# A change to a kernel

A Trainium2 kernel in Tile. Each change is traced through the code before it is run; then its result is given, and at the end why.

## The inputs

From the reference program:

~~~python
D_MODEL = 1024
BATCH = 1
SEQ = 512
DEPTH = 1
DEC_BATCH = 8
DEC_SEQ = 1
PAST_LEN = 4096
PAGE_SIZE = 128
HEAD_DIM = 64
N_HEADS_A = 16
N_KV_A = 2
GROUP_A = N_HEADS_A // N_KV_A
WINDOW_A = 128
DILATED_PAIRS = ((128, 1), (512, 4), (2048, 16))
N_GROUPS_B = 3
HEADS_PER_GROUP_B = 4
SPAN = 128
BLOCK = 128
D_FF = ((8 * D_MODEL + 2) // 3 + 255) // 256 * 256
ROPE_THETA = 10000.0
NORM_EPS = 1e-6
NEG_INF = -1e30
Q_A_WIDTH = N_HEADS_A * HEAD_DIM
KV_A_WIDTH = N_KV_A * HEAD_DIM
B_WIDTH = N_GROUPS_B * HEADS_PER_GROUP_B * HEAD_DIM
OUT_B_WIDTH = HEADS_PER_GROUP_B * HEAD_DIM
N_IN = Q_A_WIDTH + 2 * KV_A_WIDTH + 3 * B_WIDTH + 2 * D_MODEL
kernel_name = "gated_swa_sink_dilated_hybrid_step"
_drawn_inputs = setup_inputs
def setup_inputs(seed: int = 0) -> dict:
    key = jax.random.key(seed)
    ks = jax.random.split(key, 16)
    f32 = jnp.float32
    la = min(WINDOW_A, PAST_LEN)
    lb = [min(w, PAST_LEN) for (w, _) in DILATED_PAIRS]
    nrm = jax.random.normal
    return {
        "x_prompt": nrm(ks[0], (BATCH, SEQ, D_MODEL), f32),
        "x_sample": nrm(ks[1], (DEC_BATCH, DEC_SEQ, D_MODEL), f32),
        "cache_a_kv": nrm(ks[2], (DEPTH, DEC_BATCH, la, 2, N_KV_A, HEAD_DIM), f32),
        "cache_b1_kv": nrm(ks[3], (DEPTH, DEC_BATCH, lb[0], 2, HEADS_PER_GROUP_B, HEAD_DIM), f32),
        "cache_b2_kv": nrm(ks[4], (DEPTH, DEC_BATCH, lb[1], 2, HEADS_PER_GROUP_B, HEAD_DIM), f32),
        "cache_b3_kv": nrm(ks[5], (DEPTH, DEC_BATCH, lb[2], 2, HEADS_PER_GROUP_B, HEAD_DIM), f32),
        "norm1_g": 1.0 + 0.02 * nrm(ks[6], (DEPTH, D_MODEL), f32),
        "w_in": nrm(ks[7], (DEPTH, D_MODEL, N_IN), f32) * D_MODEL ** -0.5,
        "sinks": 0.5 * nrm(ks[8], (DEPTH, N_HEADS_A), f32),
        "w_pa": nrm(ks[9], (DEPTH, Q_A_WIDTH, D_MODEL), f32) * Q_A_WIDTH ** -0.5,
        "w_pb": nrm(ks[10], (DEPTH, OUT_B_WIDTH, D_MODEL), f32) * OUT_B_WIDTH ** -0.5,
        "w_o": nrm(ks[11], (DEPTH, D_MODEL, D_MODEL), f32) * D_MODEL ** -0.5,
        "norm2_g": 1.0 + 0.02 * nrm(ks[12], (DEPTH, D_MODEL), f32),
        "w_gu": nrm(ks[13], (DEPTH, D_MODEL, 2 * D_FF), f32) * D_MODEL ** -0.5,
        "w_down": nrm(ks[14], (DEPTH, D_FF, D_MODEL), f32) * D_FF ** -0.5,
        "final_norm_g": 1.0 + 0.02 * nrm(ks[15], (D_MODEL,), f32),
    }
def setup_inputs(seed=0):
    import zlib
    import numpy as np
    out = dict(_drawn_inputs(seed))
    spreads = {}
    factors = {'norm1_g': 2.737, 'sinks': 8.0, 'norm2_g': 3.936, 'final_norm_g': 2.832}
    for name, (base, spread) in spreads.items():
        noise = np.random.default_rng([zlib.crc32(name.encode()), seed]).standard_normal(out[name].shape)
        drawn = base * np.exp(spread * noise) if base else spread * noise
        out[name] = __import__('jax').numpy.asarray(drawn.astype(out[name].dtype))
    for name, factor in factors.items():
        out[name] = (out[name] * factor).astype(out[name].dtype)
    return out
~~~

## The kernel

This version passes the check below. Parts that the changes do not touch are left out, as marked.

~~~python
import math
from contextlib import ExitStack
from itertools import chain
import concourse.bass as bass
import concourse.tile as tile
from concourse import mybir
from concourse.masks import make_identity
F32 = mybir.dt.float32
F32R = mybir.dt.float32r
BF16 = mybir.dt.bfloat16
AF = mybir.ActivationFunctionType
ALU = mybir.AluOpType
AX = mybir.AxisListType
P = 128
D = 1024
NK = 8
NS = 8
NP = 512
# ... lines 19 to 24 stand in the diff
EPS = 1e-6
NEG = -1e30
SC = HD ** -0.5
C_KA, C_VA, C_QB, C_KB, C_VB, C_GA, C_GB = 1024, 1152, 1280, 2048, 2816, 3584, 4608
DIL = (1, 4, 16)
SWAP = [i ^ 1 for i in range(32)]
FB = (0.5, 0.7, 0.6, 1.0, 7.0, 3.0, 1.2)
FA2 = 0.6
FA = 0.6
COPY_FROM = 44
COPY_RATE = (0.2, 0.65)
NWO = 5
WUA = 1
NORM_AT = ((0, 0), (1, 0))
NPTA = 3
NQS = 3
NPA = 4
GAHEAD = 6
TAX = (4, 5)
LATER = 7
XCOPY = ("avav", "aaaa")
SQ = "vavaa"
AFT = (7, 7, 7, 7)
# ... lines 48 to 53 stand in the diff
    nc = tc.nc
    PSUM = bass.MemoryType.PSUM
    caches_b = (cache_b1, cache_b2, cache_b3)
    win = w_in[0]
    root = ExitStack()
    base = root.enter_context(tc.tile_pool(name="base", bufs=1, side="left"))
    wp = root.enter_context(tc.tile_pool(name="wp", bufs=2, side="left"))
    hm = root.enter_context(tc.tile_pool(name="hm", bufs=2, side="left"))
    work = root.enter_context(tc.tile_pool(name="work", bufs=2, side="left"))
    dram = root.enter_context(tc.tile_pool(name="dram", bufs=1, space=bass.MemoryType.DRAM))
    early = ExitStack()
    ep = early.enter_context(tc.tile_pool(name="ep", bufs=1, side="left"))
    apsum = ExitStack()
    mm = root.enter_context(tc.tile_pool(name="mm", bufs=2, space=PSUM))
    ps_s = apsum.enter_context(tc.tile_pool(name="ps_s", bufs=2, space=PSUM))
    ps_t = apsum.enter_context(tc.tile_pool(name="ps_t", bufs=1, space=PSUM))
    ps_o = apsum.enter_context(tc.tile_pool(name="ps_o", bufs=1, space=PSUM))
    ident = base.tile([P, P], F32, name="ident")
    make_identity(nc, ident)
# ... lines 73 to 75 left out
    nc.scalar.activation(nhalf, ones[:, 0:1], AF.Copy, scale=-0.5)
    epst = base.tile([P, 1], F32, name="epst")
    nc.vector.memset(epst, EPS)
    g2 = base.tile([P, NK], F32, name="g2")
    copies = []
    for b in range(NS):
        copies.append((o_sa[0, b, 0:127], cache_a[0, b, 1:128]))
        copies.append((o_sb1[0, b, 0:127], cache_b1[0, b, 1:128]))
        for r in range(0, 511, 256):
            e = min(r + 256, 511)
            copies.append((o_sb2[0, b, r:e], cache_b2[0, b, r + 1:e + 1]))
        for r in range(0, 2047, 512):
            e = min(r + 512, 2047)
            copies.append((o_sb3[0, b, r:e], cache_b3[0, b, r + 1:e + 1]))
    copies.reverse()
    due = [0.0]
    def issue_copy(after, n):
        due[0] += n
        with tc.issue_after(after.ins):
            while due[0] >= 1.0 and copies:
                due[0] -= 1.0
                o, i = copies.pop()
                nc.scalar.dma_start(o.rearrange("r a h d -> r (a h d)"), i.rearrange("r a h d -> r (a h d)"))
    last_load = [None]
    def load_plain(src, kc):
        def go(name):
            raw = wp.tile([P, NK, P], F32, tag="raw", name="raw_" + name, bufs=RAW)
            last_load[0] = nc.sync.dma_start(raw[:, :kc], src.rearrange("(k p) n -> p k n", p=P)).ins
            return raw
        return go
    def load_pa(m):
        def go(name):
            raw = wp.tile([P, NK, P], F32, tag="raw", name="raw_" + name, bufs=RAW)
            for kv in range(2):
                nc.sync.dma_start(raw[64 * kv:64 * kv + 64], wpa_v[kv, :, :, P * m:P * m + P])
            return raw
        return go
    pools = {}
    def split_plain(raws, kc, name, pool=wp, bufs=2):
        raw = raws[0]
        hi = pool.tile([P, NK, P], F32R, tag="whi", name="whi_" + name, bufs=bufs)
        lo = pool.tile([P, NK, P], F32R, tag="wlo", name="wlo_" + name, bufs=bufs)
        a = nc.scalar.activation(hi[:, :kc], raw[:, :kc], AF.Copy)
        nc.vector.tensor_tensor(lo[:, :kc], raw[:, :kc], hi[:, :kc].bitcast(F32), op=ALU.subtract)
# ... lines 120 to 127 stand in the diff
            lo = wp.tile([P, NK, P], F32R, tag="wlo", name="wlo_" + name, bufs=2)
            for h, c0 in enumerate(cols):
                raw = raws[h % len(raws)]
                iv = raw[:, :, c0:c0 + 64].rearrange("p k (h d) -> p k h d", h=2)
                hv = hi[:, :, 64 * h:64 * h + 64].rearrange("p k (d h) -> p k h d", h=2)
                lv = lo[:, :, 64 * h:64 * h + 64].rearrange("p k (d h) -> p k h d", h=2)
                a = nc.scalar.activation(hv, iv, AF.Copy)
                (nc.gpsimd if name in POOLW else nc.vector).tensor_tensor(lv, iv, hv.bitcast(F32), op=ALU.subtract)
            return hi, lo, a
        return go
    RAW = 3
    wpa_v = w_pa[0].rearrange("(k c d) n -> k d c n", k=2, d=HD)
    jobs = []
    def cols_of(src, c0):
        return src[:, c0:c0 + P]
    for i in range(6):
        jobs.append((f"qb{i}", NK, [load_plain(cols_of(win, C_QB + P * i), NK)], split_rope([0, 64])))
    for i in range(6):
        jobs.append((f"kb{i}", NK, [load_plain(cols_of(win, C_KB + P * i), NK)], split_rope([0, 64])))
    for i in range(6):
        jobs.append((f"vb{i}", NK, [load_plain(cols_of(win, C_VB + P * i), NK)], split_plain))
    jobs.append(("ka", NK, [load_plain(cols_of(win, C_KA), NK)], split_rope([0, 64])))
    jobs.append(("va", NK, [load_plain(cols_of(win, C_VA), NK)], split_plain))
    for i in range(4):
        jobs.append((f"qa{2 * i}", NK, [load_plain(cols_of(win, P * i), NK), load_plain(cols_of(win, 512 + P * i), NK)],
                     split_rope([0, 0])))
        jobs.append((f"qa{2 * i + 1}", NK, None, split_rope([64, 64])))
    gate = lambda i: (f"ga{i}", NK, [load_plain(cols_of(win, C_GA + P * i), NK)], split_plain)
    for i in range(4):
        jobs.append(gate(i))
    for i in range(NK):
        jobs.append((f"gb{i}", NK, [load_plain(cols_of(win, C_GB + P * i), NK)], split_plain))
    for i in range(NK):
        jobs.append((f"pb{i}", 2, [load_plain(cols_of(w_pb[0], P * i), 2)], split_plain))
    for i in range(4, GAHEAD):
        jobs.append(gate(i))
    for i in range(NK):
        jobs.append((f"pa{i}", NK, [load_pa(i)], split_plain))
        if i + GAHEAD < NK:
# ... lines 167 to 179 stand in the diff
    def load_to(n):
        while n_load[0] < min(n, len(jobs)):
            name, kc, loads, _ = jobs[n_load[0]]
            raws[n_load[0]] = [ld(f"{name}_{e}") for e, ld in enumerate(loads)] if loads else raws[n_load[0] - 1]
            n_load[0] += 1
    def split_to(n):
        while n_split[0] < min(n, len(jobs)):
            i = n_split[0]
            name, kc, _, sp = jobs[i]
            load_to(i + 2)
            hi, lo, a = sp(raws.pop(i), kc, name)
            issue_copy(a, COPY_RATE[0 if i < COPY_FROM else 1])
            ready[i] = (hi, lo)
            n_split[0] += 1
    def weights(name, ahead=1):
        n = order[name]
        split_to(n + 1)
        load_to(n + 4)
        split_to(n + 1 + ahead)
        return ready.pop(n)
    later = []
    def run_later():
        while later:
            later.pop(0)()
    def project_steps(ps, w, kc, xh, xl, k0=0, first=True, last=True, hs=(0, 1), spans=None):
        hi, lo = w
        sls = [slice(*e) for e in (spans or [SPAN[h] for h in hs])]
        for k in range(kc):
            st, en = first and k == 0, last and k == kc - 1
            for i, sl in enumerate(sls):
                nc.tensor.matmul(ps[i], hi[:, k], xh[:, k0 + k, sl], start=st, stop=False)
                nc.tensor.matmul(ps[i], hi[:, k], xl[:, k0 + k, sl], start=False, stop=False)
            for i, sl in enumerate(sls):
                last_mm[0] = nc.tensor.matmul(ps[i], lo[:, k], xh[:, k0 + k, sl], start=False, stop=en).ins
            if k == min(LATER, kc - 1):
                run_later()
            yield 0.333 * len(hs)
    def project(*a, **k):
        for _ in project_steps(*a, **k):
            pass
# ... lines 220 to 235 left out
    def mm_tile(name):
        t = mm.tile([P, 1024], F32, tag="mm", name=name)
        return t, (t[:, 256:512], t[:, 512:776]), t[:, 256:776]
    h_hi = hm.tile([P, NK, T], F32R, tag="hm", name="h_hi")
    h_lo = hm.tile([P, NK, T], F32R, tag="hm", name="h_lo")
# ... lines 241 to 249 left out
    n1 = n1ctx.enter_context(tc.tile_pool(name="n1", bufs=1, side="right"))
# ... lines 251 to 254 left out
    g1 = n1.tile([P, NK], F32, name="g1")
# ... lines 256 to 271 left out
    def norm_square(j):
        c0, n, _ = blocks[j]
        if SQ[j] == "v":
            sq = n1.tile([P, D], F32, tag="sqv", name=f"sq{j}")
            nc.vector.tensor_tensor_reduce(out=sq[:n], in0=xts[j][:n], in1=xts[j][:n], scale=1.0, scalar=0.0,
                                           op0=ALU.mult, op1=ALU.add, accum_out=st[:n, j:j + 1])
        else:
            sq = n1.tile([P, D], F32, tag="sqa", name=f"sq{j}")
            nc.scalar.activation(sq[:n], xts[j][:n], AF.Square, accum_out=st[:n, j:j + 1])
    def norm_roots():
        nc.vector.tensor_scalar(st[:, 5:10], st[:, 0:5], 1.0 / D, EPS, op0=ALU.mult, op1=ALU.add)
        nc.gpsimd.tensor_tensor(st[:, 10:15], st[:, 5:10], nhalf.to_broadcast([P, 5]), op=ALU.pow)
        for j in range(5):
            n = blocks[j][1]
            dg = n1.tile([P, P], F32, tag="dgx", name=f"dgx{j}", bufs=5)
# ... lines 287 to 293 left out
    def half_x(h):
        sl = slice(256 * h, 256 * h + 256)
# ... lines 296 to 301 left out
        for i in range(4):
# ... lines 303 to 308 left out
            dst = x_t[:, 2 * i:2 * i + 2, sl]
# ... lines 310 to 313 left out
    def sample_x():
# ... lines 315 to 318 left out
        hs = n1.tile([P, NK, NS], F32, name="hs")
# ... lines 320 to 322 left out
    def norm_spread():
        for js in ((0, 1, 2, 3), (4,)):
            c0, c1 = blocks[js[0]][0], blocks[js[-1]][0] + blocks[js[-1]][1]
            bc = bank_of(f"spr{js[0]}")
            for i, j in enumerate(js):
                c, n, _ = blocks[j]
# ... lines 329 to 332 left out
    st = n1.tile([P, 15], F32, name="st")
    nc.vector.memset(st, 1.0)
    gt = mm.tile([P, 1024], F32, tag="mm", name="g1t")
# ... lines 336 to 359 left out
    def rope(ps2, dst, name, blocked=False):
        roped.add(name)
        z = work.tile([P, T], F32, tag="z", name="z_" + name)
        zs = work.tile([P, T], F32, tag="zs", name="zs_" + name)
# ... lines 364 to 366 left out
        nc.vector.tensor_tensor(zs, zs, sin, op=ALU.mult)
# ... lines 368 to 380 left out
            zr = work.tile([P, T], F32, tag="zs", name="zr_" + name)
# ... lines 382 to 391 left out
        tp = ps_t.tile([P, 512], F32, tag="t", name="tt_" + name)
# ... lines 393 to 398 left out
    bw = bmix.enter_context(tc.tile_pool(name="bw", bufs=2, side="right"))
    bs = bmix.enter_context(tc.tile_pool(name="bs", bufs=1, side="right"))
# ... lines 401 to 422 left out
        sl = slice(pr * P, pr * P + P)
# ... lines 424 to 448 left out
        kc = bs.tile([P, 4, 256], F32, tag="kvc", name=f"kc{g}{b0}", bufs=3)
# ... lines 450 to 455 left out
        nc.gpsimd.tensor_tensor(kc, kc, qc, op=ALU.mult)
# ... lines 457 to 483 left out
        tp = ps_t.tile([P, 512], F32, tag="t", name="tps")
# ... lines 485 to 540 left out
        _, pst, ps2 = mm_tile(f"psqb{ch}")
# ... lines 542 to 562 left out
        _, pst, ps2 = mm_tile(f"pskb{ch}")
# ... lines 564 to 572 left out
        _, pst, ps2 = mm_tile(f"psvb{ch}")
# ... lines 574 to 587 left out
        def go():
            tv = to_tokens(z, QORD, "va")
            nc.scalar.activation(va, tv, AF.Copy)
            tv = to_tokens(ka, [384], "ka")
            nc.vector.tensor_copy(nat(ka_l), unperm(tv[:, 0]))
            ts_ = ps_s.tile([P, 512], F32, tag="s", name="vsa")
            nc.tensor.transpose(ts_[:NS, :P], z[:, NP:], ident)
            nc.tensor.transpose(ts_[:NS, P:2 * P], ka[:, NP:], ident)
            nc.vector.tensor_copy(kva_s[:, 1], ts_[:NS, :P])
            nc.vector.tensor_copy(nat(kva_s[:, 0]), unperm(ts_[:NS, P:2 * P]))
            nc.gpsimd.dma_start(o_pa[0, 0, :, 0].rearrange("t h d -> t (h d)"), ka_l)
            nc.gpsimd.dma_start(o_pa[0, 0, :, 1].rearrange("t h d -> t (h d)"), va[:, 3])
            nc.gpsimd.dma_start(o_sa[0, :, 127].rearrange("b a h d -> b a (h d)"), kva_s)
# ... lines 601 to 605 left out
        _, pst, ps2 = mm_tile(f"psga{m}")
# ... lines 607 to 612 left out
        nc.scalar.activation(ta, ta, AF.Tanh, scale=0.5)
# ... lines 614 to 616 left out
        _, pst, ps2 = mm_tile("pska")
# ... lines 618 to 620 left out
        _, pst, ps2 = mm_tile("psva")
# ... lines 622 to 702 left out
    units = [(pr, c) for pr in range(2) for c in range(4)]
# ... lines 704 to 728 left out
    aw = amix.enter_context(tc.tile_pool(name="aw", bufs=2, side="right"))
# ... lines 730 to 756 left out
    def a_scores(qd, j, kv):
        m0 = 128 if j == 0 else 0
        rows = slice(64 * kv, 64 * kv + 64)
        h0 = kv * 8 + qd * 4
# ... lines 761 to 767 left out
        st = aw.tile([P, 6, 4], F32, tag="sta", name=f"sta{qd}{j}{kv}", bufs=3)
        for i2 in range(2):
# ... lines 770 to 775 left out
            for e in range(2):
                i = 2 * i2 + e
                nc.vector.tensor_tensor_reduce(out=p[:, i, m0:], in0=s[:, 256 * e + m0:256 * e + 256], in1=mask_a[:, m0:],
                                               scale=1.0, scalar=NEG, op0=ALU.add, op1=ALU.max, accum_out=st[:, 0, i:i + 1])
# ... lines 780 to 789 left out
    def a_values(qd, j, ps):
        rel = (1,) if j == 0 else (0, 1)
        pts_ = {}
        for r in rel:
            for kv in range(2):
                tp = ps_t.tile([P, 512], F32, tag="t", name=f"ta{qd}{j}{kv}{r}")
# ... lines 796 to 822 left out
    def a_sample():
# ... lines 824 to 833 left out
        for b4 in range(2):
            tp = ps_t.tile([P, 512], F32, tag="t", name=f"tka{b4}")
# ... lines 836 to 866 left out
        tp = ps_t.tile([P, 512], F32, tag="t", name="tpsa")
# ... lines 868 to 880 left out
        for kv in range(2):
            rows = slice(64 * kv, 64 * kv + 64)
            nc.scalar.activation(oa_hi[rows, :, NP:], pov[rows, :, :, kv], AF.Copy)
            nc.vector.tensor_tensor(oa_lo[rows, :, NP:], pov[rows, :, :, kv], oa_hi[rows, :, NP:].bitcast(F32), op=ALU.subtract)
    samp = a_sample()
    prev = None
    for unit in [(qd, j) for qd in range(2) for j in range(4)] + [None]:
        sg_ = both_scores(*unit) if unit else None
        vg_ = a_values(*prev) if prev else None
        ps = None
        while sg_ is not None or vg_ is not None:
            if sg_ is not None:
                done, ps = advance(sg_)
                sg_ = None if done else sg_
            fill(FA)
            if vg_ is not None:
                done, _ = advance(vg_)
                vg_ = None if done else vg_
            fill(FA2)
        prev = (*unit, ps) if unit else None
        next(samp, None)
    for _ in samp:
        pass
    fill(1e9)
    run_later()
    amix.close()
    apsum.close()
    xr = root.enter_context(tc.tile_pool(name="xr", bufs=1, side="right"))
    x2 = xr.tile([P, NK, T], F32, name="x2")
    lps = root.enter_context(tc.tile_pool(name="lps", bufs=4, space=PSUM))
    lw = root.enter_context(tc.tile_pool(name="lw", bufs=2, side="right"))
    nc.sync.dma_start(x2, x_spill)
    mid = ExitStack()
    mp = mid.enter_context(tc.tile_pool(name="mp", bufs=1, side="right"))
    m_hi = mp.tile([P, NK, T], F32R, name="m_hi")
    m_lo = mp.tile([P, NK, T], F32R, name="m_lo")
    for m in range(NK):
        w = weights(f"pa{m}")
        _, pst, ps2 = mm_tile(f"pspa{m}")
        project(pst, w, NK, oa_hi, oa_lo)
        ta = tas.pop(m)
        nc.vector.scalar_tensor_tensor(ta, ta, 1.0, ps2, op0=ALU.add, op1=ALU.mult)
        nc.vector.tensor_tensor(ta, ta, tb[:, m], op=ALU.add)
        nc.scalar.activation(m_hi[:, m], ta, AF.Copy, scale=0.5)
        nc.vector.scalar_tensor_tensor(m_lo[:, m], ta, 0.5, m_hi[:, m].bitcast(F32), op0=ALU.mult, op1=ALU.subtract)
        if m + GAHEAD < NK:
            for _ in gate_a(m + GAHEAD):
# ... lines 928 to 949 stand in the diff
            summed[h] = (a.ins, v.ins)
# ... lines 951 to 1053 stand in the diff
        dst = y_p[0, t0:t0 + P * w].rearrange("(b p) d -> p b d", p=P)
# ... lines 1055 to 1061 stand in the diff
    def emit(js):
        n, w = tok[js[0]][1], len(js)
        st = fin.tile([P, 2, 2], F32, name=f"fst{js[0]}")
        nc.vector.tensor_reduce(out=st[:n, 0, :w], in_=ssq[:n, js[0]:js[0] + w], op=ALU.add, axis=AX.X)
        nc.vector.tensor_scalar(st[:n, 0, :w], st[:n, 0, :w], 1.0 / D, EPS, op0=ALU.mult, op1=ALU.add)
        nc.gpsimd.tensor_tensor(st[:n, 1, :w], st[:n, 0, :w], nhalf[:n].to_broadcast([n, w]), op=ALU.pow)
        dst, src = put(js, st[:, 1], D)
        nc.scalar.dma_start(dst[:, :, 512:], src[:, :, 512:])
    LAST = ((3, 0, P), (4, P, P), (0, 2 * P, NS))
    fpart = fin.tile([P, 9], F32, name="fpart")
# ... lines 1072 to 1128 stand in the diff
        nc.scalar.dma_start(o.rearrange("r a h d -> r (a h d)"), i.rearrange("r a h d -> r (a h d)"))
    root.close()
_INS = ["x_prompt", "x_sample", "cache_a_kv", "cache_b1_kv", "cache_b2_kv", "cache_b3_kv", "norm1_g", "w_in", "sinks",
        "w_pa", "w_pb", "w_o", "norm2_g", "w_gu", "w_down", "final_norm_g"]
_OUTS = [(1, 512, 1024), (8, 1, 1024), (1, 1, 128, 2, 2, 64), (1, 1, 128, 2, 4, 64), (1, 1, 512, 2, 4, 64), (1, 1, 512, 2, 4, 64),
         (1, 8, 128, 2, 2, 64), (1, 8, 128, 2, 4, 64), (1, 8, 512, 2, 4, 64), (1, 8, 2048, 2, 4, 64)]
def _constants():
    import numpy as np
    f = np.float32
    half = HD // 2
    inv = f(1.0) / np.power(10000.0, np.arange(half) / half).astype(f)
    pos = np.concatenate([np.arange(NP, dtype=f), np.full(NS, 4096.0, f)])
    r = np.arange(P) % HD
    ang = (pos[None, :] * inv[r // 2][:, None]).astype(f)
    sgn = np.where(r % 2 == 0, -1.0, 1.0).astype(f)
    cos, sin = np.cos(ang).astype(f), (np.sin(ang) * sgn[:, None]).astype(f)
    q = np.arange(P)[:, None]
    k = np.arange(P)[None, :]
    mask_a = np.concatenate([np.where(k >= q, 0.0, NEG), np.where(k <= q, 0.0, NEG)], 1).astype(f)
    mask_b = np.full((P, 4, 512), NEG, f)
    r2 = np.arange(256)[None, :]
    for c in range(4):
        t = 4 * q + c
        i = q // 32
        key = 128 * np.maximum(i - 1, 0) + r2
        ok = (key <= t) & (key >= t - 128)
        mask_b[:, c, :256] = np.where(ok, 0.0, NEG)
        mask_b[:, c, 256:384] = np.where(k <= q, 0.0, NEG)
        mask_b[:, c, 384:] = np.where((k <= q) & ((q - k) % 4 == 0), 0.0, NEG)
    mask_r = (np.arange(P)[:, None] // 16 == np.arange(NS)[None, :]).astype(f)
    return {"k_cos": cos, "k_sin": sin, "k_mask_a": mask_a, "k_mask_b": mask_b, "k_mask_r": mask_r}
def kernel(**inputs):
    import numpy as np
# ... lines 1162 to 1165 left out
    feeds = {f"in_{n}": np.ascontiguousarray(inputs[n]) for n in _INS}
    feeds.update(_constants())
    for name, a in feeds.items():
        arrays[name] = a
        args.append(nc.dram_tensor(name, a.shape, mybir.dt.from_np(a.dtype), kind="ExternalInput").ap())
    for i, shape in enumerate(_OUTS):
        args.append(nc.dram_tensor(f"out_{i}", shape, F32, kind="ExternalOutput").ap())
# ... lines 1173 to 1176 left out
~~~

## The check

Each version is built for the chip and then run in the instruction-level simulator with its race detector on. The run must end, and the outputs must be finite and agree with the reference within bounds. A version can fail by a data race, a semaphore race, a deadlock, NaN or inf, wrong values, a read of memory that it has not written, or a refusal by the build. The simulator fills memory that was never written with NaN and refuses most reads of bytes that still belong to an earlier tile. Tile gives a tile its slot at its first write; tiles of one tag take their slots in the order in which the code first writes them, while other ready work may be reordered; a deadlock over slots is found when the kernel is built.

## Change 1, to the kernel above

~~~diff
--- before.py
+++ after.py
@@ -19,6 +19,8 @@
 T = NS + NP
 HT = 264
 SPAN = ((0, 256), (256, T))
+HH = T // 2
+SPAN2 = ((0, HH), (HH, T))
 HD = 64
 DFF = 2816
 NF = DFF // P
@@ -48,6 +50,9 @@
 LOADS = 'w142w3cw'
 ORDERED = 1
 POOLW = ("qb0", "qb1")
+NCL = 2
+NLA = 4
+STEP_RATE = 0.2
 def trunk_kernel(tc, x_prompt, x_sample, cache_a, cache_b1, cache_b2, cache_b3, norm1_g, w_in, sinks,
                  w_pa, w_pb, w_o, norm2_g, w_gu, w_down, final_g, cos_d, sin_d, mask_a_d, mask_b_d, mask_r_d,
                  y_p, y_s, o_pa, o_pb1, o_pb2, o_pb3, o_sa, o_sb1, o_sb2, o_sb3):
@@ -120,8 +125,12 @@
         return hi, lo, a
     def split_wo(raws, kc, name):
         return split_plain(raws, kc, name, pools["wo"], NWO)
-    def split_ff(raws, kc, name):
-        return split_plain(raws, kc, name, pools["ff"], 2)
+    def split_cl(raws, kc, name):
+        raw, wt = raws[0], pools["cl"]
+        e = 2 * int(name[2:])
+        a = nc.scalar.activation(wt[:, e], raw, AF.Copy)
+        nc.vector.tensor_tensor(wt[:, e + 1], raw, wt[:, e].bitcast(F32), op=ALU.subtract)
+        return wt[:, e], wt[:, e + 1], a
     def split_rope(cols):
         def go(raws, kc, name):
             hi = wp.tile([P, NK, P], F32R, tag="whi", name="whi_" + name, bufs=2)
@@ -167,13 +176,9 @@
             jobs.append(gate(i + GAHEAD))
     for i in range(NK):
         jobs.append((f"wo{i}", NK, [load_plain(cols_of(w_o[0], P * i), NK)], split_plain if i < NK - NWO else split_wo))
-    for i in range(NF):
+    for i in range(NCL):
         jobs.append((f"wg{i}", NK, [load_plain(cols_of(w_gu[0], P * i), NK)], split_plain))
-        jobs.append((f"wu{i}", NK, [load_plain(cols_of(w_gu[0], DFF + P * i), NK)], split_ff))
-    for i in range(NK):
-        for k0 in (0, 8, 16):
-            kc = min(8, NF - k0)
-            jobs.append((f"wd{i}_{k0}", kc, [load_plain(w_down[0, k0 * P:(k0 + kc) * P, P * i:P * i + P], kc)], split_ff if (i * 3 + k0 // 8) % 2 else split_plain))
+        jobs.append((f"wu{i}", NK, [load_plain(cols_of(w_gu[0], DFF + P * i), NK)], split_cl))
     order = {j[0]: n for n, j in enumerate(jobs)}
     n_load, n_split = [0], [0]
     raws, ready = {}, {}
@@ -928,22 +933,26 @@
                 pass
     late.close()
     early.close()
-    def bank(name, h):
-        t = lps.tile([P, 512], F32, tag="b", name=name)
-        return t[:, :SPAN[h][1] - SPAN[h][0]]
+    def bank(name):
+        return lps.tile([P, 512], F32, tag="b", name=name)[:, :HH]
+    def banks(name):
+        t = mm.tile([P, 1024], F32, tag="mm", name=name)
+        return t[:, :HH], t[:, 512:512 + HH]
     turns = [0]
-    def pair(name, kind=None):
+    def pair(name):
         turns[0] += 1
-        if (kind or "mb"[turns[0] % 2]) == "m":
-            return mm_tile(name)[1]
-        return [bank(f"{name}{h}", h) for h in range(2)]
+        if turns[0] % 2 == 0:
+            return banks(name)
+        return [bank(f"{name}{h}") for h in range(2)]
     pools["wo"] = mid.enter_context(tc.tile_pool(name="wop", bufs=NWO, side="right"))
-    accs = [lw.tile([P, SPAN[h][1] - SPAN[h][0]], F32, tag=f"acc{h}", name=f"acc{h}", bufs=1) for h in range(2)]
+    nw = mid.enter_context(tc.tile_pool(name="nw", bufs=2, side="right"))
+    op2 = root.enter_context(tc.tile_pool(name="op2", bufs=2, side="left"))
+    accs = [nw.tile([P, HH], F32, tag=f"acc{h}", name=f"acc{h}", bufs=1) for h in range(2)]
     summed = {}
     def residual(m, h, pso):
-        sl = slice(*SPAN[h])
+        sl = slice(*SPAN2[h])
         nc.vector.tensor_tensor(x2[:, m, sl], x2[:, m, sl], pso, op=ALU.add)
-        sq = accs[h] if m == 0 else work.tile([P, HT], F32, tag="z", name=f"sqo{h}{m}")[:, :SPAN[h][1] - SPAN[h][0]]
+        sq = accs[h] if m == 0 else work.tile([P, HT], F32, tag="z", name=f"sqo{h}{m}")[:, :HH]
         a = nc.scalar.activation(sq, x2[:, m, sl], AF.Square)
         if m:
             v = nc.vector.tensor_tensor(accs[h], accs[h], sq, op=ALU.add)
@@ -951,103 +960,272 @@
     for m in range(NK - NWO):
         w = weights(f"wo{m}")
         psos = pair(f"pso{m}")
-        project(psos, w, NK, m_hi, m_lo)
+        project(psos, w, NK, m_hi, m_lo, spans=SPAN2)
         for h in range(2):
             residual(m, h, psos[h])
     wos = {}
-    h2_hi = hm.tile([P, NK, T], F32R, tag="hm", name="h2_hi")
-    h2_lo = hm.tile([P, NK, T], F32R, tag="hm", name="h2_lo")
+    QOF = {(0, 0): 0, (1, 0): 1, (1, 1): 2, (0, 1): 3}
+    hq = op2.tile([P, 4, 4, HH], F32, tag="opT", name="hq")
+    hb_hi = hm.tile([P, 4, 4, HH], F32R, tag="hm", name="hb_hi")
+    hb_lo = hm.tile([P, 4, 4, HH], F32R, tag="hm", name="hb_lo")
+    pools["cl"] = op2.tile([P, 2 * NCL, NK, P], F32R, tag="opT", name="wcl")
     def norm2(h):
         acc = accs[h]
-        blk = ((0, P), (P, P), (2 * P, NS))[:2 + h]
-        wd = SPAN[h][1] - SPAN[h][0]
-        pn = bank(f"psn{h}", h)
+        blk = ((0, P), (P, P), (2 * P, HH - 2 * P))
+        pn = bank(f"psn{h}")
         for i, (c, n) in enumerate(blk):
             nc.tensor.matmul(pn[:n, i:i + 1], acc[:, c:c + n], ones[:, 0:1], start=(i == 0), stop=True, skip_group_check=True)
-        rt = lw.tile([P, 6], F32, tag="rt", name=f"rt{h}")
+        rt = nw.tile([P, 6], F32, tag="rt", name=f"rt{h}")
         nc.vector.memset(rt, 1.0)
         for i, (c, n) in enumerate(blk):
             nc.vector.tensor_scalar(rt[:n, i:i + 1], pn[:n, i:i + 1], 1.0 / D, EPS, op0=ALU.mult, op1=ALU.add)
         nc.gpsimd.tensor_tensor(rt[:, 3:6], rt[:, 0:3], nhalf.to_broadcast([P, 3]), op=ALU.pow)
         yield
-        bc = bank(f"psr{h}", h)
+        bc = bank(f"psr{h}")
         for i, (c, n) in enumerate(blk):
-            dg = lw.tile([P, P], F32, tag="dg", name=f"dg{h}{i}", bufs=3)
+            dg = nw.tile([P, P], F32, tag="dg", name=f"dg{h}{i}", bufs=3)
             nc.vector.tensor_scalar_mul(dg[:n, :n], ident[:n, :n], rt[:n, 3 + i:4 + i])
             nc.tensor.matmul(bc[:, c:c + n], ones[:n, :], dg[:n, :n], start=(i == 0), stop=True, skip_group_check=True)
-        sl = slice(*SPAN[h])
+        sl = slice(*SPAN2[h])
         for m in range(NK):
-            hf = work.tile([P, HT], F32, tag="zs", name=f"h2f{h}{m}")[:, :wd]
-            nc.vector.scalar_tensor_tensor(hf, x2[:, m, sl], g2[:, m:m + 1], bc, op0=ALU.mult, op1=ALU.mult)
-            nc.scalar.activation(h2_hi[:, m, sl], hf, AF.Copy)
-            (nc.gpsimd if h == 0 and m % 2 else nc.vector).tensor_tensor(h2_lo[:, m, sl], hf, h2_hi[:, m, sl].bitcast(F32), op=ALU.subtract)
+            q, i = QOF[m % 2, h], m // 2
+            nc.vector.scalar_tensor_tensor(hq[:, q, i], x2[:, m, sl], g2[:, m:m + 1], bc, op0=ALU.mult, op1=ALU.mult)
+            nc.scalar.activation(hb_hi[:, q, i], hq[:, q, i], AF.Copy)
+            (nc.gpsimd if h == 0 and m % 2 else nc.vector).tensor_tensor(hb_lo[:, q, i], hq[:, q, i], hb_hi[:, q, i].bitcast(F32), op=ALU.subtract)
     norms = [norm2(h) for h in range(2)]
     for h in range(2):
         for m in range(NK - NWO, NK):
             if h == 0:
                 wos[m] = weights(f"wo{m}")
-            pso = mm_tile(f"pso{m}")[1][h] if m % 2 else bank(f"pso{m}{h}", h)
-            project((pso,), wos[m], NK, m_hi, m_lo, hs=(h,))
+            pso = banks(f"pso{m}")[h] if m % 2 else bank(f"pso{m}{h}")
+            project((pso,), wos[m], NK, m_hi, m_lo, hs=(h,), spans=SPAN2[h:h + 1])
             residual(m, h, pso)
             if h == 1 and m == NK - NWO:
                 next(norms[0])
             if h == 1 and m == NK - NWO + 1:
                 next(norms[0], None)
-    mid.close()
-    gp = root.enter_context(tc.tile_pool(name="gp", bufs=1, side="left"))
-    g_hi = gp.tile([P, NF, T], F32R, name="g_hi")
-    g_lo = gp.tile([P, NF, T], F32R, name="g_lo")
-    ffp = root.enter_context(tc.tile_pool(name="ffp", bufs=2, side="left"))
-    pools["ff"] = ffp
-    def gated(m, h, pg, pu):
-        sl = slice(*SPAN[h])
-        sg = work.tile([P, HT], F32, tag="z", name=f"sg{m}{h}")[:, :SPAN[h][1] - SPAN[h][0]]
-        nc.scalar.activation(sg, pg, AF.Silu)
-        nc.vector.tensor_tensor(sg, sg, pu, op=ALU.mult)
-        nc.scalar.activation(g_hi[:, m, sl], sg, AF.Copy)
-        nc.vector.tensor_tensor(g_lo[:, m, sl], sg, g_hi[:, m, sl].bitcast(F32), op=ALU.subtract)
+    gq = {}
+    def new_gq(i):
+        gq[i] = op2.tile([P, 4, HH], F32, tag="gq", name=f"gq{i}")
+    def project_q(ps, w, h):
+        hi, lo = w
+        for k in range(NK):
+            q, i = QOF[k % 2, h], k // 2
+            nc.tensor.matmul(ps, hi[:, k], hb_hi[:, q, i], start=k == 0, stop=False)
+            nc.tensor.matmul(ps, hi[:, k], hb_lo[:, q, i], start=False, stop=False)
+            nc.tensor.matmul(ps, lo[:, k], hb_hi[:, q, i], start=False, stop=k == NK - 1)
+    new_gq(0)
     wgu = []
-    for m in range(2):
+    for m in range(NCL):
         with tc.issue_after(summed[1][0]) if m + 1 > WUA else ExitStack(), tc.issue_after(summed[1][1]) if m + 1 > WUA else ExitStack():
             wgu.append((weights(f"wg{m}"), weights(f"wu{m}")))
-    for h in range(2):
-        for m in range(2):
-            pg, pu = mm_tile(f"psg{m}{h}")[1][h], bank(f"psu{m}{h}", h)
-            project((pg,), wgu[m][0], NK, h2_hi, h2_lo, hs=(h,))
-            if h == 0 and (m, 0) in NORM_AT:
-                next(norms[1], None)
-            project((pu,), wgu[m][1], NK, h2_hi, h2_lo, hs=(h,))
-            if h == 0 and (m, 1) in NORM_AT:
-                next(norms[1], None)
-            gated(m, h, pg, pu)
-    for m in range(2, NF):
-        pgs, pus = pair(f"psg{m}", "m"), pair(f"psu{m}", "b")
-        project(pgs, weights(f"wg{m}"), NK, h2_hi, h2_lo)
-        project(pus, weights(f"wu{m}"), NK, h2_hi, h2_lo)
-        for h in range(2):
-            gated(m, h, pgs[h], pus[h])
-    fin = root.enter_context(tc.tile_pool(name="fin", bufs=1, side="left"))
-    ytp = hm.tile([P, 4, D], F32, tag="hm", name="ytp")
-    yts = hm.tile([P, 2, D], F32, tag="hm", name="yts")
-    gf = yts[:, 1]
-    nc.gpsimd.dma_start(gf, final_g.unsqueeze(0).to_broadcast([P, D]))
+    def classical(m, h):
+        pg, pu = banks(f"psg{m}{h}")[h], bank(f"psu{m}{h}")
+        project_q(pg, wgu[m][0], h)
+        if h == 0 and (m, 0) in NORM_AT:
+            next(norms[1], None)
+        project_q(pu, wgu[m][1], h)
+        if h == 0 and (m, 1) in NORM_AT:
+            next(norms[1], None)
+        g = gq[m // 2][:, QOF[m % 2, h]]
+        nc.scalar.activation(g, pg, AF.Silu)
+        nc.vector.tensor_tensor(g, g, pu, op=ALU.mult)
+    for m in range(NCL):
+        classical(m, 0)
+    for _ in norms[1]:
+        pass
+    mid.close()
+    op3 = root.enter_context(tc.tile_pool(name="op3", bufs=2, side="right"))
+    ffp = root.enter_context(tc.tile_pool(name="ffp", bufs=1, side="right"))
+    fin = root.enter_context(tc.tile_pool(name="fin", bufs=1, side="right"))
+    TQ = {"q4": 0, "q5": 1, "q6": 2, "q7": 3}
+    BQ = {"q1": 0, "q2": 1, "q3": 2}
+    trickle = []
+    def sums(b, th, tl, i, engines):
+        t = ffp.tile([P, 4, HH], F32, tag="t", name=f"t{nsum[0]}")
+        nsum[0] += 1
+        def op(e, o, x, y, f):
+            return lambda: engines[e].tensor_tensor(t[:, o], x, y, op=f)
+        return [op(0, 1, b[:, 0], b[:, 3], ALU.subtract), op(1, 3, b[:, 3], b[:, 2], ALU.subtract),
+                op(2, 2, b[:, 2], t[:, 1], ALU.add), op(3, 0, b[:, 1], t[:, 2], ALU.subtract),
+                lambda: nc.scalar.activation(th[:, :, i], t, AF.Copy),
+                lambda: nc.vector.tensor_tensor(tl[:, :, i], t, th[:, :, i].bitcast(F32), op=ALU.subtract)]
+    nsum = [0]
+    ht_hi = op3.tile([P, 4, 4, HH], F32R, tag="opT", name="ht_hi")
+    ht_lo = op3.tile([P, 4, 4, HH], F32R, tag="opT", name="ht_lo")
+    for i in range(4):
+        for f in sums(hq[:, :, i], ht_hi, ht_lo, i, (nc.vector, nc.gpsimd, nc.vector, nc.gpsimd)):
+            f()
+    GROUPS = ((0, 4), (4, 4), (8, 3))
+    ops_of = {"h": (hb_hi, hb_lo, ht_hi, ht_lo)}
+    def group_ops(j):
+        if j not in ops_of:
+            ops_of[j] = (op3.tile([P, 3, 4, HH], F32R, tag="opB", name=f"gb_hi{j}"), op3.tile([P, 3, 4, HH], F32R, tag="opB", name=f"gb_lo{j}"),
+                         (op3 if j == 2 else op2).tile([P, 4, 4, HH], F32R, tag="opT", name=f"gt_hi{j}"),
+                         (op3 if j == 2 else op2).tile([P, 4, 4, HH], F32R, tag="opT", name=f"gt_lo{j}"))
+        return ops_of[j]
+    def split_pair(n):
+        j = min(n // 4, 2)
+        i = n - GROUPS[j][0]
+        b = gq.pop(n)
+        def parts():
+            bh, bl, th, tl = group_ops(j)
+            nc.scalar.activation(bh[:, :, i], b[:, :3], AF.Copy)
+            nc.vector.tensor_tensor(bl[:, :, i], b[:, :3], bh[:, :, i].bitcast(F32), op=ALU.subtract)
+            trickle[:0] = sums(b, th, tl, i, (nc.vector, nc.gpsimd, nc.vector, nc.gpsimd))
+        trickle.append(parts)
+    class Unit:
+        def __init__(self, kind, n, p=0):
+            self.kind, self.n, self.p = kind, n, p
+            self.name = f"u{n}" if kind == "h" else f"d{n}{p}"
+            self.np = 4 if kind == "h" else GROUPS[n][1]
+            self.w = {}
+        def load(self):
+            self.raw = []
+            for e in range(2):
+                if self.kind == "h":
+                    src = cols_of(w_gu[0], e * DFF + P * self.n)
+                else:
+                    k0 = 2 * GROUPS[self.n][0] * P
+                    src = w_down[0, k0:k0 + 2 * self.np * P, P * (2 * self.p + e):P * (2 * self.p + e) + P]
+                pool = ffp if n_raw[0] % 4 == 3 else wp
+                raw = pool.tile([P, NK, P], F32, tag="raw", name=f"raw_{self.name}{e}", bufs=1 if pool is ffp else RAW)
+                n_raw[0] += 1
+                nc.sync.dma_start(raw[:, :2 * self.np], src.rearrange("(k p) n -> p k n", p=P))
+                self.raw.append(raw[:, :2 * self.np].rearrange("p (i e) n -> p e i n", e=2))
+        def prepare(self, q):
+            (a11, a12), (a21, a22) = ((r[:, 0], r[:, 1]) for r in self.raw)
+            if q == "q5":
+                self.s = [ffp.tile([P, 4, P], F32, tag="s", name=f"s{self.name}{e}", bufs=2)[:, :self.np] for e in range(2)]
+                nc.gpsimd.tensor_tensor(self.s[0], a21, a22, op=ALU.add)
+                nc.gpsimd.tensor_tensor(self.s[1], self.s[0], a11, op=ALU.add)
+                nc.gpsimd.tensor_tensor(a21, a11, a21, op=ALU.add)
+            if q == "q3":
+                nc.gpsimd.tensor_tensor(self.s[1], self.s[1], a12, op=ALU.add)
+            src = {"q1": a11, "q2": a12, "q4": a22, "q7": a21}.get(q)
+            if src is None:
+                src = self.s[0 if q == "q5" else 1]
+            e = n_op[0] % 2
+            if e == 0:
+                pool = ffp if n_op[0] // 2 % 3 == 2 else wp
+                n = 1 if pool is ffp else 2
+                op_pair[:] = [pool.tile([P, NK, P], F32R, tag=t, name=f"{t}_{self.name}{q}", bufs=n) for t in ("whi", "wlo")]
+            n_op[0] += 1
+            hi, lo = (t[:, 4 * e:4 * e + self.np] for t in op_pair)
+            a = nc.scalar.activation(hi, src, AF.Copy)
+            nc.vector.tensor_tensor(lo, src, hi.bitcast(F32), op=ALU.subtract)
+            issue_copy(a, STEP_RATE)
+            self.w[q] = (hi, lo)
+        def product(self, q, ps, start):
+            hi, lo = self.w.pop(q)
+            bh, bl, th, tl = ops_of[self.kind if self.kind == "h" else self.n]
+            xh, xl, j = (th, tl, TQ[q]) if q in TQ else (bh, bl, BQ[q])
+            for i in range(self.np):
+                first, end = start and i == 0, i == self.np - 1
+                nc.tensor.matmul(ps, hi[:, i], xh[:, j, i], start=first, stop=False, skip_group_check=True)
+                nc.tensor.matmul(ps, hi[:, i], xl[:, j, i], start=False, stop=False, skip_group_check=True)
+                nc.tensor.matmul(ps, lo[:, i], xh[:, j, i], start=False, stop=end, skip_group_check=True)
+        def run(self, q):
+            tt, sub, add = nc.vector.tensor_tensor, ALU.subtract, ALU.add
+            if q == "q1":
+                self.a, self.e = banks(f"psa_{self.name}")
+                self.zs = work.tile([P, T], F32, tag="zs", name=f"zs{self.name}")
+                self.z = work.tile([P, T], F32, tag="z", name=f"z{self.name}")
+                self.s1, self.u = self.zs[:, :HH], self.zs[:, HH:]
+                self.v, self.c22 = self.z[:, :HH], self.z[:, HH:]
+            if q == "q4":
+                self.f = bank(f"psf_{self.name}")
+            if q == "q6":
+                self.b = bank(f"psb_{self.name}")
+            self.product(q, {"q1": self.a, "q2": self.a, "q3": self.e, "q5": self.e}.get(q, None) if q in ("q1", "q2", "q3", "q5")
+                         else self.f if q == "q4" else self.b, q in ("q1", "q4", "q5", "q6"))
+            if q == "q1":
+                nc.scalar.activation(self.s1, self.a, AF.Copy)
+            if q == "q6":
+                tt(self.v, self.b, self.s1, op=sub)
+            (self.gated if self.kind == "h" else self.down)(q, tt, sub, add)
+        def gated(self, q, tt, sub, add):
+            if q == "q1" and self.n % 2 == 0:
+                new_gq(self.n // 2)
+            g = gq[self.n // 2]
+            g0, g1 = (g[:, QOF[self.n % 2, h]] for h in range(2))
+            if q == "q7":
+                tt(self.u, self.b, self.s1, op=sub)
+                tt(self.c22, self.u, self.e, op=sub)
+                tt(self.u, self.u, self.f, op=add)
+            if q == "q2":
+                nc.scalar.activation(g0, self.a, AF.Silu)
+                nc.gpsimd.tensor_tensor(g0, g0, self.u, op=ALU.mult)
+            if q == "q3":
+                tt(self.v, self.e, self.v, op=sub)
+                nc.scalar.activation(g1, self.v, AF.Silu)
+                nc.gpsimd.tensor_tensor(g1, g1, self.c22, op=ALU.mult)
+                if self.n % 2:
+                    split_pair(self.n // 2)
+        def down(self, q, tt, sub, add):
+            xa, xb = x2[:, 2 * self.p], x2[:, 2 * self.p + 1]
+            h0, h1 = slice(0, HH), slice(HH, T)
+            if q == "q6":
+                nc.gpsimd.tensor_tensor(xa[:, h1], xa[:, h1], self.v, op=sub)
+            if q == "q4":
+                tt(xb[:, h0], xb[:, h0], self.f, op=add)
+            if q == "q7":
+                tt(self.u, self.b, self.s1, op=sub)
+                tt(xb[:, h1], xb[:, h1], self.e, op=sub)
+                xv = xb.rearrange("p (h t) -> p h t", h=2)
+                nc.gpsimd.tensor_tensor(xv, xv, self.u.unsqueeze(1).to_broadcast([P, 2, HH]), op=add)
+            if q == "q2":
+                tt(xa[:, h0], xa[:, h0], self.a, op=add)
+            if q == "q3":
+                tt(xa[:, h1], xa[:, h1], self.e, op=add)
+    n_raw, n_op, op_pair = [0], [0], []
+    units = [Unit("h", n) for n in range(NCL, 9)] + [Unit("d", 0, p) for p in range(4)]
+    units += [Unit("h", n) for n in range(9, 17)] + [Unit("d", 1, p) for p in range(4)]
+    units += [Unit("h", n) for n in range(17, NF)] + [Unit("d", 2, p) for p in range(4)]
+    steps_ = []
+    for n, u in enumerate(units):
+        before = [(units[n - 1], "q3")] if n else []
+        late_first = (u.kind, u.n, u.p) == ("d", 2, 0)
+        steps_ += (before + [(u, "q1")] if late_first else [(u, "q1")] + before) + [(u, q) for q in ("q5", "q6", "q4", "q7", "q2")]
+    steps_.append((units[-1], "q3"))
+    loaded_u, prepared = [0], [0]
+    def load_units(n):
+        while loaded_u[0] < min(n, len(units)):
+            units[loaded_u[0]].load()
+            loaded_u[0] += 1
+    def prepare_to(n):
+        while prepared[0] < min(n, len(steps_)):
+            u, q = steps_[prepared[0]]
+            load_units(units.index(u) + (1 if q in ("q1", "q3", "q5") else 2))
+            u.prepare(q)
+            prepared[0] += 1
+    load_units(1)
+    for m in range(NCL):
+        classical(m, 1)
+        prepare_to(NLA * m)
+    split_pair(0)
+    fin_t = {}
+    def yt_of(j):
+        return fin_t["s"][:NS, 0] if j == 0 else fin_t["p"][:, j - 1]
+    tok = [(NP, NS)] + [(P * j, P) for j in range(4)]
     ssq = fin.tile([P, 5, NK], F32, name="ssq")
-    def yt_of(j):
-        return yts[:NS, 0] if j == 0 else ytp[:, j - 1]
-    tok = [(NP, NS)] + [(P * j, P) for j in range(4)]
+    ML = NK - 2
+    def start_final():
+        fin_t["p"] = op2.tile([P, 4, D], F32, tag="opT", name="ytp")
+        fin_t["s"] = op2.tile([P, 2, D], F32, tag="opT", name="yts")
+        nc.gpsimd.dma_start(fin_t["s"][:, 1], final_g.unsqueeze(0).to_broadcast([P, D]))
     def finish(m, js):
-        def go():
-            mc = slice(P * m, P * m + P)
-            tp = lps.tile([P, 512], F32, tag="b", name=f"ty{m}{js[-1]}")
-            for i, j in enumerate(js):
-                c0, n = tok[j]
-                nc.tensor.transpose(tp[:n, P * i:P * i + P], x2[:, m, c0:c0 + n], ident)
-            for i, j in enumerate(js):
-                c0, n = tok[j]
-                sq = lw.tile([P, P], F32, tag="sqy", name=f"sqy{m}{j}")
-                nc.scalar.activation(sq[:n], tp[:n, P * i:P * i + P], AF.Square, accum_out=ssq[:n, j, m:m + 1])
-                nc.vector.tensor_tensor(yt_of(j)[:, mc], tp[:n, P * i:P * i + P], gf[:n, mc], op=ALU.mult)
-        return go
+        gf = fin_t["s"][:, 1]
+        mc = slice(P * m, P * m + P)
+        tp = lps.tile([P, 512], F32, tag="b", name=f"ty{m}{js[-1]}")
+        for i, j in enumerate(js):
+            c0, n = tok[j]
+            nc.tensor.transpose(tp[:n, P * i:P * i + P], x2[:, m, c0:c0 + n], ident)
+        for i, j in enumerate(js):
+            c0, n = tok[j]
+            sq = lw.tile([P, P], F32, tag="sqy", name=f"sqy{m}{j}")
+            nc.scalar.activation(sq[:n], tp[:n, P * i:P * i + P], AF.Square, accum_out=ssq[:n, j, m:m + 1])
+            nc.vector.tensor_tensor(yt_of(j)[:, mc], tp[:n, P * i:P * i + P], gf[:n, mc], op=ALU.mult)
     def put(js, st, c1):
         w = len(js)
         t0 = tok[js[0]][0]
@@ -1055,7 +1233,7 @@
         for i, j in enumerate(js):
             nc.vector.tensor_scalar_mul(yt_of(j)[:, :512], yt_of(j)[:, :512], st[:, i:i + 1])
             nc.scalar.activation(yt_of(j)[:, 512:c1], yt_of(j)[:, 512:c1], AF.Copy, scale=st[:, i:i + 1])
-        src = ytp[:, js[0] - 1:js[0] - 1 + w]
+        src = fin_t["p"][:, js[0] - 1:js[0] - 1 + w]
         for i in range(w):
             nc.sync.dma_start(dst[:, i, :512], src[:, i, :512])
         return dst, src
@@ -1072,57 +1250,60 @@
     def emit_part():
         nc.vector.memset(fpart, 1.0)
         for i, (j, c, n) in enumerate(LAST):
-            nc.vector.tensor_reduce(out=fpart[:n, i:i + 1], in_=ssq[:n, j, :NK - 1], op=ALU.add, axis=AX.X)
+            t = fin.tile([P, 1], F32, name=f"fp{i}")
+            nc.vector.tensor_reduce(out=t[:n], in_=ssq[:n, j, :ML], op=ALU.add, axis=AX.X)
+            nc.vector.tensor_tensor(fpart[:n, i:i + 1], t[:n], ssq[:n, j, ML + 1:], op=ALU.add)
             nc.vector.tensor_scalar(fpart[:n, i:i + 1], fpart[:n, i:i + 1], 1.0 / D, EPS, op0=ALU.mult, op1=ALU.add)
     def emit_last():
-        m, h = NK - 1, 1
+        m, t0 = ML, 2 * P
         mc = slice(P * m, P * m + P)
-        sq = fin.tile([P, HT], F32, name="sqlast")
-        nc.scalar.activation(sq, x2[:, m, SPAN[h][0]:], AF.Square)
+        gf = fin_t["s"][:, 1]
+        sq = fin.tile([P, T - 2 * P], F32, name="sqlast")
+        nc.scalar.activation(sq, x2[:, m, t0:], AF.Square)
         tp = lps.tile([P, 512], F32, tag="b", name="tylast")
         pn = lps.tile([P, 512], F32, tag="b", name="psnf")
         for i, (j, c, n) in enumerate(LAST):
-            nc.tensor.transpose(tp[:n, P * i:P * i + P], x2[:, m, SPAN[h][0] + c:SPAN[h][0] + c + n], ident)
+            nc.tensor.transpose(tp[:n, P * i:P * i + P], x2[:, m, t0 + c:t0 + c + n], ident)
         for i, (j, c, n) in enumerate(LAST):
             nc.tensor.matmul(pn[:n, i:i + 1], sq[:, c:c + n], ones[:, 0:1], start=(i == 0), stop=True, skip_group_check=True)
         for c, e, n in ((0, 2, P), (2, 3, NS)):
             nc.vector.scalar_tensor_tensor(fpart[:n, 3 + c:3 + e], pn[:n, c:e], 1.0 / D, fpart[:n, c:e], op0=ALU.mult, op1=ALU.add)
         st = fpart[:, 6:9]
         nc.gpsimd.tensor_tensor(st, fpart[:, 3:6], nhalf.to_broadcast([P, 3]), op=ALU.pow)
-        dst, src = put((3, 4), st, P * m)
         for i, (j, c, n) in enumerate(LAST):
             nc.vector.scalar_tensor_tensor(yt_of(j)[:, mc], tp[:n, P * i:P * i + P], st[:n, i:i + 1], gf[:n, mc], op0=ALU.mult, op1=ALU.mult)
+        m1 = P * ML + P
+        for i, j in enumerate((3, 4)):
+            nc.scalar.activation(yt_of(j)[:, m1:], yt_of(j)[:, m1:], AF.Copy, scale=st[:, i:i + 1])
+        dst, src = put((3, 4), st, P * m)
         nc.scalar.dma_start(dst[:, :, 512:], src[:, :, 512:])
         yj = yt_of(0)
-        nc.vector.tensor_scalar_mul(yj[:, :P * m], yj[:, :P * m], st[:NS, 2:3])
+        for c0, c1 in ((0, P * m), (m1, D)):
+            nc.vector.tensor_scalar_mul(yj[:, c0:c1], yj[:, c0:c1], st[:NS, 2:3])
         nc.sync.dma_start(y_s.rearrange("s o d -> (s o) d"), yj)
-    def down(m, h, pd):
-        sl = slice(*SPAN[h])
-        nc.vector.tensor_tensor(x2[:, m, sl], x2[:, m, sl], pd, op=ALU.add)
-    PIECES = ((0, 8), (8, 8), (16, NF - 16))
-    for m in range(NK):
-        pds = pair(f"psd{m}", "m")
-        if m < NK - 1:
-            for k0, kc in PIECES:
-                project(pds, weights(f"wd{m}_{k0}"), kc, g_hi, g_lo, k0=k0, first=k0 == 0, last=k0 + kc == NF)
-        else:
-            wds = {}
-            for h in range(2):
-                for k0, kc in PIECES:
-                    if h == 0:
-                        wds[k0] = weights(f"wd{m}_{k0}")
-                    project(pds[h:h + 1], wds[k0], kc, g_hi, g_lo, k0=k0, first=k0 == 0, last=k0 + kc == NF, hs=(h,))
-                if h == 0:
-                    down(m, 0, pds[0])
-                    later.append(finish(m, (1, 2)))
-                    later.append(lambda: emit((1, 2)))
-                    later.append(emit_part)
-        for h in range(2):
-            if m < NK - 1 or h == 1:
-                down(m, h, pds[h])
-        if m < NK - 1:
-            later.append(finish(m, (1, 2, 3, 4)))
-            later.append(finish(m, (0,)))
+    ending = []
+    for n, (u, q) in enumerate(steps_):
+        prepare_to(n + 1 + NLA)
+        if u.kind == "d" and q == "q1" and u.p == 0:
+            while trickle:
+                trickle.pop(0)()
+        u.run(q)
+        if u.kind == "d" and u.n == 2:
+            if q == "q1" and u.p == 0:
+                start_final()
+            if q == "q7":
+                ending += [lambda m=2 * u.p + 1: finish(m, (1, 2, 3, 4)), lambda m=2 * u.p + 1: finish(m, (0,))]
+            if q == "q2" and u.p == 3:
+                ending += [lambda: finish(ML, (1, 2)), emit_part, lambda: emit((1, 2))]
+            if q == "q3" and u.p < 3:
+                ending += [lambda m=2 * u.p: finish(m, (1, 2, 3, 4)), lambda m=2 * u.p: finish(m, (0,))]
+        for _ in range(2):
+            if trickle:
+                trickle.pop(0)()
+        if ending and q not in ("q7",) and not (u.kind == "d" and u.n == 2 and u.p == 3 and q == "q2"):
+            ending.pop(0)()
+    for f in ending:
+        f()
     emit_last()
     while copies:
         o, i = copies.pop()
~~~

### Trace

1. Hunks in order.
 - Constants: HH = 260, SPAN2 = (0,260),(260,520), NCL = 2, NLA = 4.
 - `split_ff` gives way to `split_cl`, writing tile `wcl` (op2, tag opT).
 - Jobs end after wg0, wu0, wg1, wu1.
 - `bank`/`banks` return 260-column views. Pools nw (right) and op2 (left) appear, and `accs` move to nw.
 - `norm2` writes hq, hb_hi and hb_lo by quadrant. `classical` handles m = 0, 1.
 - op3, ffp and fin go right; new are `sums`, `group_ops`, `split_pair`, `Unit` and the step loop.
 - `finish`, `put`, `emit_part` and `emit_last` now leave m = 6 for last.

2. Spans. `project(..., spans=SPAN2)` gives slices 260 wide, and the PSUM views are 260 columns inside one 512-column bank. The h=0 and h=1 halves of `banks` start at columns 0 and 512, so they lie in different banks. In `norm2`, blk is 128, 128, 4, which sums to 260. Only i == 0 starts, writing 128 partitions, so the bits of the whole bank are clear for columns 1 and 2, and they overwrite. The Trainium skill's PSUM page states that clearing rule.

3. Quadrants. QOF gives b0 = B11, b1 = B21, b2 = B22, b3 = B12 (first index: parity of k chunk; second: half). `sums` gives t1 = B11−B12, t3 = B12−B22, t2 = B22+t1, t0 = B21−t2. TQ maps q4→t0, q5→t1, q6→t2, q7→t3.

4. Do the all-add weights break the scheme? s0 = a21+a22, s1 = s0+a11, a21 := a11+a21, and later s1 += a12.
 - a = a11·B11 + a12·B21 = C11.
 - q7's `u = b − s1copy` is (a21+a22+a11)(B22−B11+B12) + (a11+a21)(B12−B22) + a11·B11. The B11 coefficient is −a21−a22; B12 has 2a11+2a21+a22; B22 has a22.
 - The bookkeeping must be redone: `s1` holds +a11·B11 and `b − s1` subtracts it. B11: −(a21+a22+a11)−a11. This needs checking against t2.

5. Correction: t2 = B22+t1 = B22+B11−B12, not the value expanded in step 4. Then b after q7 has B11: a11+a21+a22; B12: −(a11+a21+a22)+a11+a21 = −a22; B22: a11+a21+a22−a11−a21 = a22. Subtracting a11·B11 leaves u = (a21+a22)B11 − a22·B12 + a22·B22.
 - f = a22(B21−B22−B11+B12), so u+f = a21·B11+a22·B21 = C21.
 - e = (a21+a22)(B11−B12), so u−e = a21·B12+a22·B22 = C22.
 - v = b(q6)−s1 = (a21+a22)B11 − (a11+a21+a22)B12 + (a11+a21+a22)B22. After q3, e gains (a21+a22+a11+a12)B22. e−v = a11·B12+a12·B22 = C12.
 The signs are consistent. `down` applies −v at q6, +f at q4, −e and +u at q7, +a at q2, +e at q3: the same identities.

6. Does e hold only q5 when q7 reads it? Steps run q1, (previous q3), q5, q6, q4, q7, q2, then q3 after the next unit's q1 (before it where `late_first` applies). Yes. q2 and q3 accumulate with start False in banks holding only a or e, and no other start enters those banks. The ACT copy of a after q1 precedes q2's matmul by the tracked dependency.

7. PSUM slots. Two units hold a/e at once (four banks in mm), f and b hold two of four lps banks, and `finish` takes one. At step (n+1, q1), unit n still awaits q3: two mm slots suffice.

8. Raw slots: three in wp plus one in ffp is four, or two units. Unit n+2 is loaded when preparing (n+1, q6), after (n, q3) has consumed a12. The in-place a21 follows its read by s0 on tracked bytes; q7 is the only later reader. Tag s has two slots: unit n's s1 is released at q3's preparation, which comes before (n+1, q5) allocates.

9. Operand pairs: whi/wlo have two in wp and one in ffp, each covering two steps. At n = 0 steps 0..4 are prepared (pairs 0, 1, 2). At n = 2 step 6 opens pair 3, reusing pair 0, whose steps 0 and 1 have run. The last trip clamps at len(steps_). wg0 and wg1 hold the wp pair first; preparation starts only after both `classical(m, 1)` calls.

10. z/zs: two slots. Unit n holds both to q3, and n+1 takes zs at q1 and z at q6. That fits. Every part read (s1, u, v, c22) is written earlier.

11. Tag opT in op2: hq and wcl, then gt0, after `sums(hq...)` and classical finish. gt1's first write follows u9's q3, after d0's last product. ytp and yts follow d1. Each handover lies after the old tile's last reader.

12. op3 opT: ht_hi, ht_lo, then gt_hi2, gt_lo2. Is this a deadlock? Pair 8 is split after u17, while u18..u21 still read ht up to (u21, q7). The write to gt_hi2 must wait. It holds the only `t` slot, so pairs 9 and 10 wait as well. gq has two slots: gq8 is released once t and the gb copies are made (gb waits only on d1, already complete), and then gq9 and gq10 fit. u18..u21 need nothing from t or gt2, so they are ready work that may pass the blocked write. In the unit steps `issue_after` edges hang on weight splits only. The wait resolves.

13. Pair membership: units 2n, 2n+1. d0 needs pairs 0..3 (units up to 7), d1 pairs 4..7 (up to 15), d2 pairs 8..10. The `while trickle` flush before d's q1 covers each. Group 2 has three pairs, six chunks, rows 2048..2815: in bounds.

14. Space at the late peak: wp 28672, hm 33280, work z/zs 8320, op2 41600, op3 58240, ffp 20544, xr 16640, lw 1024, fin about 1408; sum 209728. Visible base tiles with a 128-wide ones add about 1120: 210848 against about 212,800. In the mid phase: 28672+33280+8320+41600+16640+1024+33280+40960+3712 = 207488, plus base 1120 = 208608. Both fit on the printed lines.

15. Operands: the gpsimd calls touch g, u, v, c22, x2, raw, s, t among others, all SBUF. Each PSUM-reading vector op has one PSUM input. All start at partition 0.

16. Ending: x2 odd rows are final at q7, even rows at q3. For p = 3, `finish(6,(1,2))` after q2 reads columns 0..255, inside h0. `emit_part` sums m 0..5 plus 7. `emit_last` covers 256..519 (264 columns) and scales 0..767, 768..895 and 896..1023 once each. ytp is written before `put` sends it.

17. Weighing: no certain fault appears. The riskiest new access is the write of gt_hi2 over ht; the two gq slots close it. Remaining risks are the roughly 2 KiB space margin and slot scheduling. The forecast is a pass.

Verdict before the run: it passes the check (chance of passing: 77 in 100).

### Result

The version passed the check. It also gave the right result on a Trainium2 chip.

## Why change 1 passed

A near version read memory that it had not written, or went out of bounds:

~~~text
RuntimeError: Attempt to read data for sbuf tensor gb_hi2_9367 (id: 892) accessed memory that's potentially conflicting with
  - gb_lo1_7751 (line 1063, 
~~~

From that version to this one:

~~~diff
--- before.py
+++ after.py
@@ -1185,5 +1185,7 @@
     steps_ = []
     for n, u in enumerate(units):
-        steps_ += [(u, "q1")] + ([(units[n - 1], "q3")] if n else []) + [(u, q) for q in ("q5", "q6", "q4", "q7", "q2")]
+        before = [(units[n - 1], "q3")] if n else []
+        late_first = (u.kind, u.n, u.p) == ("d", 2, 0)
+        steps_ += (before + [(u, "q1")] if late_first else [(u, "q1")] + before) + [(u, q) for q in ("q5", "q6", "q4", "q7", "q2")]
     steps_.append((units[-1], "q3"))
     loaded_u, prepared = [0], [0]
@@ -1283,4 +1285,7 @@
     for n, (u, q) in enumerate(steps_):
         prepare_to(n + 1 + NLA)
+        if u.kind == "d" and q == "q1" and u.p == 0:
+            while trickle:
+                trickle.pop(0)()
         u.run(q)
         if u.kind == "d" and u.n == 2:
~~~

The easiest place to break was the handover into the third down group. `Unit("d", 2, 0)` at q1 reads `gb_hi2` and `gb_lo2` quadrant 0 for i = 0, 1, 2. Chunk 2 is pair 10 (units 20 and 21), whose `split_pair` is called only in (u21, q3).

The usual order places (u21, q3) after the next unit's q1. In the near version the first down product was therefore traced before `parts` for pair 10 had written chunk 2. Those bytes still belonged to an earlier tile of tag opB, and the message names `gb_hi2` against `gb_lo1`. The exact chunk is inferred, so likely.

`late_first` moves (u21, q3) ahead. The two calls popped after that step are `parts`, with the `gb` copies, and the first sum; `while trickle:` then issues the other five before `u.run(q)`. The flush alone could not help, because pair 10 would not be queued yet. `late_first` alone would leave three of the seven queued calls, both `ht`-style writes (`th`, `tl`) among them, unissued before q5 reads them (not run).

Groups 0 and 1 need neither: they follow u8 and u16, which are even, so pairs 3 and 7 were queued at (u7, q3) and (u15, q3), and two calls a step empty the queue before the group's q1. The deciding rule, writes traced before reads, comes from the code and the message.

The trace in hindsight. The forecast was right. Steps 6 and 13 hold what decided it: `late_first` and the flush stand before the group-2 reads. Step 17 instead ranked the `gt_hi2` write over `ht` as riskiest; the near run failed on `gb_hi2`.

Step 4 is false: "(a21+a22+a11)(B22−B11+B12)" should be (a11+a21+a22)(B22+B11−B12), and a11·B11 is subtracted. Step 5 corrects both. Step 13's "flush before d's q1 covers each" holds for d2 only because `late_first` has queued pair 10 by then; for d0 and d1 the queue is already empty. Step 10's "Unit n holds both to q3" is false for `zs`: its parts `s1` and `u` are last read by q2, and only `z` is held to q3, in the `h` units.

The space sums, 209728 and 207488, recount correctly. The 1120 bytes of base tiles in step 14 rest partly on left-out lines. The pass settles the space doubt and the blocked `gt_hi2` write.

To carry over. When a change defers a unit's last step past the next unit's first, and drips operand writes from a queue, check at each consumer group that the last producer's step and its queued writes are traced before the first read.
